# A change to a kernel

A Trainium2 kernel in Tile. Each change is traced through the code before it is run; then its result is given, and at the end why.

## The inputs

From the reference program:

~~~python
D_MODEL = 1024
BATCH = 1
SEQ = 512
DEPTH = 2
MLA_HEADS = 8
MLA_NOPE = 64
MLA_ROPE = 32
MLA_V = 64
Q_LORA = 384
KV_LORA = 256
MLA_WIDTH = MLA_HEADS * MLA_V
DIL_PAIRS = ((128, 1), (512, 4), (2048, 16))
DIL_GROUPS = 3
DIL_HEADS = 8
DIL_HD = 64
DIL_WIDTH = DIL_HEADS * DIL_HD
ROT_DIM = DIL_HD // 4
MIX_WIDTH = MLA_WIDTH + DIL_WIDTH
ROPE_THETA = 500000.0
Q_BLOCK = 128
EPS = 1e-6
IN_SPLITS = (Q_LORA, KV_LORA, MLA_ROPE, MLA_WIDTH, 3 * DIL_GROUPS * DIL_WIDTH, DIL_WIDTH)
IN_WIDTH = Q_LORA + KV_LORA + MLA_ROPE + MLA_WIDTH + 3 * DIL_GROUPS * DIL_WIDTH + DIL_WIDTH
kernel_name = "hymba_mla_dilated_window_encoder"
_drawn_inputs = setup_inputs
def setup_inputs(seed: int = 0) -> dict:
    key = jax.random.key(seed)
    ks = jax.random.split(key, 10)
    f32 = jnp.float32
    x = jax.random.normal(ks[0], (BATCH, SEQ, D_MODEL), f32)
    norm_g = 1.0 + 0.02 * jax.random.normal(ks[1], (DEPTH, D_MODEL), f32)
    w_in = jax.random.normal(ks[2], (DEPTH, D_MODEL, IN_WIDTH), f32) * D_MODEL ** -0.5
    q_norm_g = 1.0 + 0.02 * jax.random.normal(ks[3], (DEPTH, Q_LORA), f32)
    kv_norm_g = 1.0 + 0.02 * jax.random.normal(ks[4], (DEPTH, KV_LORA), f32)
    w_uq = jax.random.normal(ks[5], (DEPTH, Q_LORA, MLA_HEADS * (MLA_NOPE + MLA_ROPE)), f32) * Q_LORA ** -0.5
    w_ukv = jax.random.normal(ks[6], (DEPTH, KV_LORA, MLA_HEADS * (MLA_NOPE + MLA_V)), f32) * KV_LORA ** -0.5
    w_out = jax.random.normal(ks[7], (DEPTH, MIX_WIDTH, D_MODEL), f32) * MIX_WIDTH ** -0.5
    final_g = 1.0 + 0.02 * jax.random.normal(ks[8], (D_MODEL,), f32)
    return {"x": x, "norm_g": norm_g, "w_in": w_in, "q_norm_g": q_norm_g, "kv_norm_g": kv_norm_g,
            "w_uq": w_uq, "w_ukv": w_ukv, "w_out": w_out, "final_g": final_g}
def setup_inputs(seed=0):
    import zlib
    import numpy as np
    out = dict(_drawn_inputs(seed))
    spreads = {}
    factors = {'norm_g': 8.0, 'q_norm_g': 8.0, 'kv_norm_g': 8.0, 'final_g': 2.999}
    for name, (base, spread) in spreads.items():
        noise = np.random.default_rng([zlib.crc32(name.encode()), seed]).standard_normal(out[name].shape)
        drawn = base * np.exp(spread * noise) if base else spread * noise
        out[name] = __import__('jax').numpy.asarray(drawn.astype(out[name].dtype))
    for name, factor in factors.items():
        out[name] = (out[name] * factor).astype(out[name].dtype)
    return out
~~~

## The kernel

This version passes the check below. Parts that the changes do not touch are left out, as marked.

~~~python
from contextlib import ExitStack
import concourse.bass as bass
import concourse.tile as tile
from concourse import bass_utils, mybir
from concourse.masks import make_identity
F32 = mybir.dt.float32
FR = mybir.dt.float32r
AF = mybir.ActivationFunctionType
ALU = mybir.AluOpType
AX = mybir.AxisListType
S = 512
D = 1024
DEPTH = 2
EPS = 1e-6
BIG = -1e30
Q0, KV0, KR0, GA0, DQ0, GB0 = 0, 384, 640, 672, 1184, 5792
NG = 13
AHEAD, RATE, LAG, CAP = 4, 9.0, 3.0, 9.0
STEP = 2
LG, LP, LD, LM, LC, LN = 4.0, 1.5, 6.0, 4.5, 4.0, 5.0
SHUF = [i + 8 if i < 8 else i - 8 if i < 16 else i for i in range(32)]
def forward_order():
    dk = lambda u: [("dqk", u, 0), ("dqk", u, 1)]
    r = [("ckv", 0), ("ckv", 1), ("cq", 0), ("cq", 1), ("cq", 2), ("kr", 0)]
    r += [("v", 0, 0)] + dk(0) + [("mv", 0), ("muk", 0), ("muq", 0)] + dk(1) + [("muq", 1)]
    r += [("v", 1, 0)] + dk(2) + [("muk", 1), ("muq", 2), ("ga", 0)] + dk(3) + [("muq", 3)]
    r += [("v", 2, 0)] + dk(4) + [("ga", 1), ("mv", 1), ("muk", 2), ("muq", 4)] + dk(5) + [("muq", 5), ("gb", 0)]
    r += [("v", 0, 1), ("muk", 3), ("muq", 6), ("ga", 2)] + dk(6) + [("muq", 7), ("gb", 1)] + dk(7) + [("ga", 3)]
    r += [("v", 1, 1)] + dk(8) + dk(9) + [("v", 2, 1)] + dk(10) + dk(11) + [("gb", 2), ("gb", 3)]
    return r
def unit(u):
    return u % 6 // 2, 2 * (u // 6) + u % 2
def plan():
    t = []
    for task in ORDER:
        n = {"v": 4, "mv": 1, "muk": 1, "muq": 1}.get(task[0], 2)
        t += [task + (i,) for i in range(n)]
    for n in range(8):
        t += [("wo", n, i) for i in range(2)]
    return t
ORDER = forward_order()
PLAN = plan()
WCOLS = {"muk": 256, "muq": 384}
def F(a):
    return a.bitcast(F32)
class Weave:
    def __init__(self, rate, cap):
        self.rate, self.cap = rate, cap
        self.done, self.clock = {}, 0.0
    def ready(self, needs, lagged=True):
        return all(n in self.done and (not lagged or self.clock >= self.done[n] + lag) for n, lag in needs)
    def run(self, main, sides):
        main, sides = list(main), [list(s) for s in sides]
        cur, act, after = None, [None] * len(sides), [0.0] * len(sides)
# ... lines 55 to 102 left out
def hybrid_encoder(ctx, tc, xT, wst, gains, tables, masks, out):
    nc = tc.nc
    PSUM = bass.MemoryType.PSUM
    const = ctx.enter_context(tc.tile_pool(name="const", bufs=1))
    sb = ctx.enter_context(tc.tile_pool(name="sb", bufs=1))
    ps = ctx.enter_context(tc.tile_pool(name="ps", bufs=1, space=PSUM))
    dram = ctx.enter_context(tc.tile_pool(name="dram", bufs=1, space=bass.MemoryType.DRAM))
    uid = [0]
    def t(shape, dtype, tag, bufs):
        uid[0] += 1
        return sb.tile(shape, dtype, name=f"{tag}_{uid[0]}", tag=tag, bufs=bufs)
    def hl():
        return t([128, 2, S], FR, "hl", 15)
    def ogt():
        return t([128, S], F32, "og", 6)
    def xl():
        return t([128, S], F32, "xl", 3)
    def tmp():
        return t([128, S], F32, "tmp", 6)
    def sm(n, tag):
        return t([128, n], F32, "sm" + tag, 2)
    def psum(tag, bufs):
        uid[0] += 1
        return ps.tile([128, S], F32, name=f"{tag}_{uid[0]}", tag=tag, bufs=bufs)
    def acc():
        return psum("acc", 3)
    def sco():
        return psum("sco", 2)
    def tra():
        return psum("tra", 2)
    def pvo():
        return psum("pvo", 1)
    ident = const.tile([128, 128], F32, name="ident")
    make_identity(nc, ident)
    ones = const.tile([128, 2], F32, name="ones")
    nc.vector.memset(ones, 1.0)
    gn = const.tile([128, 2 * NG + 8], F32, name="gn")
    nc.sync.dma_start(gn, gains)
    msk = const.tile([128, 768], F32, name="msk")
    csq = const.tile([128, S], F32, name="csq")
    kbd = const.tile([128, 2, 2, S], FR, name="kbd")
    kml = [const.tile([128, 2, S], FR, name=f"kml{i}") for i in range(2)]
    x1d = dram.tile([D, S], F32, name="x1d")
    queue = [(l, i) for l in range(DEPTH) for i in range(len(PLAN))]
    ready = {}
    emitted = [0]
    def prefetch(upto):
        while emitted[0] < min(upto, len(queue)):
            l, i = queue[emitted[0]]
            c = WCOLS.get(PLAN[i][0], 512)
            raw = t([128, 512], F32, "wraw", 3)
            nc.sync.dma_start(raw[:, :c], wst[l * len(PLAN) + i, :, :c])
            w = t([128, 2, 512], FR, "whl", 5)
            nc.scalar.copy(w[:, 0, :c], raw[:, :c])
            nc.vector.tensor_tensor(w[:, 1, :c], raw[:, :c], F(w[:, 0, :c]), op=ALU.subtract)
            ready[(l,) + PLAN[i]] = w
            emitted[0] += 1
    used = [0]
    def weight(*key):
        used[0] += 1
        prefetch(used[0] + AHEAD)
        return ready.pop(key)
    def split(dst_hi, dst_lo, src):
        nc.scalar.copy(dst_hi, src)
        nc.vector.tensor_tensor(dst_lo, src, F(dst_hi), op=ALU.subtract)
    def rsqrt(y, m, n):
        z = sm(16, "z")
        nc.scalar.activation(y, m, AF.Ln)
        nc.scalar.activation(y, y, AF.Exp, scale=-0.5)
        nc.vector.tensor_tensor(z[:, :n], y, y, op=ALU.mult)
        nc.vector.tensor_tensor(z[:, :n], z[:, :n], m, op=ALU.mult)
        nc.vector.tensor_scalar(z[:, :n], z[:, :n], -0.5, 1.5, op0=ALU.mult, op1=ALU.add)
        nc.vector.tensor_tensor(y, y, z[:, :n], op=ALU.mult)
    def bcast(cols):
        b = tra()
        for i in range(4):
            nc.tensor.transpose(b[:, 128 * i:128 * i + 128], cols(i), ident)
        return b
    def triple(a, w, h, first, last):
        nc.tensor.matmul(a, w[:, 0], h[:, 0], start=first, stop=False)
        nc.tensor.matmul(a, w[:, 0], h[:, 1], start=False, stop=False)
        nc.tensor.matmul(a, w[:, 1], h[:, 0], start=False, stop=last)
    def quads(a, w, hs, k0, n):
        for k, hk in enumerate(hs, k0):
            triple(a, w[:, :, 128 * (k % 4):128 * (k % 4) + 128], hk, k == 0, k == n - 1)
        return 0.65 * len(hs)
    def sumsq_cols(sq, both):
        c = tra()
        for i in range(4):
            nc.tensor.matmul(c[:, i:i + 1], sq[:, 128 * i:128 * i + 128], ones[:, 0:1], start=True, stop=True)
        if both:
            for i in range(4):
                nc.tensor.matmul(c[:, 4 + i:5 + i], sq[:, i::4], ones[:, 0:1], start=True, stop=True)
        return c
    class Layer:
        pass
    def add_square(L, x):
        q = tmp()
        nc.scalar.activation(q, x, AF.Square)
        if L.ss is None:
            L.ss = q
        else:
            nc.gpsimd.tensor_tensor(L.ss, L.ss, q, op=ALU.add)
    def take_x(L, k, x):
        hk = hl()
        nc.scalar.mul(hk[:, 0], x, L.g(k))
        nc.vector.scalar_tensor_tensor(hk[:, 1], x, L.g(k), F(hk[:, 0]), op0=ALU.mult, op1=ALU.subtract)
        L.h.append(hk)
        add_square(L, x)
    layers = []
    for l in range(DEPTH):
        L = Layer()
        L.l, L.h, L.ss = l, [], None
        L.g = lambda j, l=l: gn[:, NG * l + j:NG * l + j + 1]
        L.raw, L.lat, L.gate, L.v, L.mv, L.q, L.og, L.st, L.p, L.mla = ({} for _ in range(10))
        L.mo, L.do = [None] * 4, [None] * 4
        layers.append(L)
    Z = Layer()
    Z.ss, Z.x = None, []
    for k in range(8):
        x = ogt() if k < 6 else xl()
        nc.sync.dma_start(x, xT[128 * k:128 * k + 128])
        take_x(layers[0], k, x)
        if k == 1:
            prefetch(2)
    nc.sync.dma_start(csq, tables[3])
    nc.sync.dma_start(msk, masks)
    nc.gpsimd.memset(F(kbd), 0.0)
    def norm(L):
        cols = sumsq_cols(L.ss, True)
        rms = t([128, 8], F32, "rms", 1)
        L.rst = t([128, 8], F32, "rst", 1)
        nc.vector.tensor_scalar(rms, cols[:, 0:8], 1.0 / D, EPS, op0=ALU.mult, op1=ALU.add)
        rsqrt(L.rst, rms, 8)
        L.r2 = t([128, 4], F32, "r2", 1)
        nc.vector.tensor_tensor(L.r2, L.rst[:, 0:4], L.rst[:, 0:4], op=ALU.mult)
        yield 0.0, LN
        L.rb = t([128, S], F32, "rb", 1)
        nc.scalar.copy(L.rb, bcast(lambda i: L.rst[:, i:i + 1].to_broadcast([128, 128])))
        L.cd, L.sd, L.csk = t([128, S], F32, "cd", 1), t([128, S], F32, "sd", 1), tmp()
        for j, tb in enumerate((L.cd, L.sd, L.csk)):
            nc.sync.dma_start(tb, tables[j])
            nc.vector.tensor_tensor(tb, tb, L.rb, op=ALU.mult)
        yield 0.4, LN
    def half_chunks(L, key):
        a = acc()
        for i in range(2):
            w = weight(L.l, *key, i)
            for j in range(0, 4, STEP):
                cost = quads(a, w, L.h[4 * i + j:4 * i + j + STEP], 4 * i + j, 8)
                if i == 0 or j + STEP < 4:
                    yield cost, 0.0
        return a
    def latent_chunk(L, name, c):
        a = yield from half_chunks(L, (name, c))
        r = ogt()
        nc.scalar.copy(r, a)
        q = tmp()
        nc.scalar.activation(q, r, AF.Square)
        if c == 0:
            L.raw[name] = [r]
            L.raw[name, "sq"] = q
        else:
            L.raw[name].append(r)
            s = L.raw[name, "sq"]
            nc.gpsimd.tensor_tensor(s, s, q, op=ALU.add)
        yield 0.65 * STEP, 0.0
    def latent(L, name, n, g0):
        c4 = sumsq_cols(L.raw.pop((name, "sq")), False)
        m = sm(4, "m")
        y = sm(4, "y")
        nc.vector.tensor_tensor(m, c4[:, 0:4], L.r2, op=ALU.mult)
        nc.vector.tensor_scalar(m, m, 1.0 / (128 * n), EPS, op0=ALU.mult, op1=ALU.add)
        rsqrt(y, m, 4)
        nc.vector.tensor_tensor(y, y, L.rst[:, 0:4], op=ALU.mult)
        yield 0.0, LN
        b = bcast(lambda i: y[:, i:i + 1].to_broadcast([128, 128]))
        L.lat[name] = []
        for c, r in enumerate(L.raw.pop(name)):
            f = tmp()
            nc.vector.scalar_tensor_tensor(f, r, L.g(g0 + c), b, op0=ALU.mult, op1=ALU.mult)
            d = hl()
            split(d[:, 0], d[:, 1], f)
            L.lat[name].append(d)
        yield 0.4, LN
    def rope_key(L):
        a = yield from half_chunks(L, ("kr", 0))
        ta, tb = tmp(), tmp()
        nc.vector.tensor_tensor(ta[64:128], a[0:64], L.csk[0:64], op=ALU.mult)
        nc.vector.tensor_tensor(tb[64:128], a[64:128], L.csk[64:128], op=ALU.mult)
        nc.vector.tensor_tensor(ta[64:128], ta[64:128], tb[64:128], op=ALU.add)
        for kt in kml:
            split(kt[64:128, 0], kt[64:128, 1], ta[64:128])
        yield 0.65 * STEP, 0.0
    def gate(L, name, p):
        a = yield from half_chunks(L, (name, p))
        z = tmp()
        nc.vector.tensor_tensor(z, a, L.rb, op=ALU.mult)
        g = t([128, S], F32, "gate", 2)
        nc.scalar.activation(g, z, AF.Tanh, scale=0.5)
        nc.vector.scalar_tensor_tensor(g, g, 1.0, z, op0=ALU.add, op1=ALU.mult)
        L.gate[name, p] = g
        yield 0.65 * STEP, 0.0
    def gated(o, g):
        f = tmp()
        nc.vector.scalar_tensor_tensor(f, o, 0.5, g, op0=ALU.mult, op1=ALU.mult)
        d = hl()
        split(d[:, 0], d[:, 1], f)
        return d
    def merge_rows(bank, o, a, where):
        r, q = slice(64 * a, 64 * a + 64), slice(64 - 64 * a, 128 - 64 * a)
        s2 = tmp()
        nc.scalar.copy(s2[r], bank[q])
        for dst, src in where:
            nc.vector.tensor_tensor(dst(o)[r], src(bank)[r], src(s2)[r], op=ALU.add)
# ... lines 318 to 321 left out
        pt = t([128, 2, S], FR, "pt", 2)
        split(pt[:, 0], pt[:, 1], b)
        return pt
    full = [(lambda o: o, lambda b: b)]
    def mla_values(L, half):
        w = weight(L.l, "mv", half, 0)
        ckv = L.lat["ckv"]
# ... lines 329 to 362 left out
    def mla_scores(L, hd, hq):
# ... lines 364 to 366 left out
        o, lc, nm = L.mla[p]
        q, kt = L.q["m", hd], kml[a]
        for qb in (2 * hq, 2 * hq + 1):
            s = sco()
            triple(s, q[:, :, 128 * qb:128 * qb + 128], kt, True, True)
            nc.vector.tensor_reduce(nm[:, qb, a:a + 1], s, axis=AX.X, op=ALU.max, negate=True)
            pt = t([128, S], F32, "p", 8)
            nc.scalar.activation(pt, s, AF.Exp, bias=nm[:, qb, a:a + 1], scale=1.0, accum_out=lc[:, qb, a:a + 1])
            L.p["m", hd, qb] = pt
        yield 1.3, 1.0
    def mla_head(L, hd):
        p, a = hd // 2, hd % 2
        o, lc, nm = L.mla[p]
# ... lines 380 to 394 left out
            if hq == 1:
                merge_rows(pv, o, a, full)
            yield 0.9, LP
        if a == 1:
            nc.vector.reciprocal(lc, lc)
    def expand(cols):
        ex = tmp()
        nc.scalar.copy(ex.rearrange("p (b a d) -> p b a d", b=4, a=2), cols.unsqueeze(3).to_broadcast([128, 4, 2, 64]))
        return ex
    def mla_out(L, p):
        o, lc, nm = L.mla.pop(p)
        ex = expand(lc)
        yield 0.0, LC
        b = bcast(lambda i: ex[:, 128 * i:128 * i + 128])
        nc.vector.tensor_tensor(o, o, b, op=ALU.mult)
        L.mo[p] = gated(o, L.gate.pop(("ga", p)))
        yield 0.4, 2.0
    def dil_values(L, g, half):
        banks = [acc(), acc()]
        for i in range(4):
# ... lines 415 to 437 left out
    def rope(L, a, order):
        t1, u = tmp(), tmp()
        nc.vector.stream_shuffle(u, a, SHUF)
        nc.vector.tensor_tensor(t1, a, L.cd, op=ALU.mult)
        nc.gpsimd.tensor_tensor(u, u, L.sd, op=ALU.mult)
        if order == "nat":
            nc.vector.tensor_tensor(t1, t1, u, op=ALU.add)
            return t1
        f = tmp()
        if order == "res":
            v = lambda x: x.rearrange("p (t r) -> p t r", r=4)
            nc.vector.tensor_tensor(f.rearrange("p (r t) -> p t r", r=4), v(t1), v(u), op=ALU.add)
        else:
            v = lambda x: x.rearrange("p (b c) -> p b c", c=64)
            nc.vector.tensor_tensor(v(f)[:, 0:2], v(t1)[:, 0:8:7], v(u)[:, 0:8:7], op=ALU.add)
            nc.vector.tensor_tensor(v(f)[:, 2:8], v(t1)[:, 1:7], v(u)[:, 1:7], op=ALU.add)
        return f
    def dil_qk(L, u, qk):
        g, p = unit(u)
        a = yield from half_chunks(L, ("dqk", u, qk))
        if qk == 0:
            f = rope(L, a, "res" if g else "rot")
            q = t([128, 2, S], FR, "q", 3)
            split(q[:, 0], q[:, 1], f)
            L.q["d", u] = q
        else:
            f = rope(L, a, "res" if g else "nat")
            for i in range(2):
                r = slice(64 * i, 64 * i + 64)
                split(kbd[r, 0, i], kbd[r, 1, i], f[r])
        yield 0.65 * STEP, 0.0
    def chunked(x):
        return x.rearrange("p (b c) -> p b c", c=64)
    unrotate = [(lambda o: chunked(o)[:, 0:8:7], lambda b: chunked(b)[:, 0:2]),
                (lambda o: chunked(o)[:, 1:7], lambda b: chunked(b)[:, 2:8])]
    def near_scores(L, u, part):
        g, p = unit(u)
        q = L.q["d", u]
        if part == 0:
            L.st[p, 0] = t([128, 4, 4], F32, "st0", 3)
        st = L.st[p, 0]
        for i in (2 * part, 2 * part + 1):
            s = sco()
            c = slice(128 * i, 128 * i + 128)
            if i:
                ks = [kbd[:, lo, :, 128 * (i - 1):128 * (i + 1)] for lo in range(2)]
                so = s.rearrange("p (a x) -> p a x", a=2)
            else:
                ks = [kbd[:, lo].rearrange("p a (c x) -> p a c x", c=4)[:, :, 0:4:3] for lo in range(2)]
                so = s.rearrange("p (a c x) -> p a c x", a=2, c=2)
            nc.tensor.matmul(so, q[:, 0, c], ks[0], start=True, stop=False)
            nc.tensor.matmul(so, q[:, 0, c], ks[1], start=False, stop=False)
            nc.tensor.matmul(so, q[:, 1, c], ks[0], start=False, stop=True)
            m = msk[:, 0:256] if i else msk[:, 256:512]
            pt = t([128, S], F32, "p", 8)
            for a in range(2):
# ... lines 494 to 498 left out
                nc.scalar.activation(pa, pa, AF.Exp, bias=st[:, i, a:a + 1], scale=-1.0,
                                     accum_out=st[:, i, 2 + a:3 + a])
            L.p["d", u, i] = pt
        yield 1.3, 1.0
    def near_out(L, u):
        g, p = unit(u)
        v = L.v[g, p]
# ... lines 506 to 525 left out
        L.og[p, g] = o
    def far_scores(L, u, part):
        g, p = unit(u)
        q = L.q["d", u]
        if g == 1 and part == 0:
            L.st[p, 1] = t([128, 4, 8], F32, "st1", 3)
        st, off = L.st[p, 1], 4 * (g - 1)
        m = msk[:, 512 + 128 * (g - 1):640 + 128 * (g - 1)]
        for rp in (part,):
            s = sco()
            pt = t([128, S], F32, "p", 8)
# ... lines 537 to 580 left out
                    nc.vector.tensor_copy(dst, src)
            yield 0.65, LP
        L.og[p, g] = o
    def combine(L, p):
        rws = []
        for which, w in ((0, 4), (1, 8)):
            st = L.st.pop((p, which))
            rows = tra()
            for i in range(4):
                nc.tensor.transpose(rows[0:w, 128 * i:128 * i + 128], st[:, i], ident)
            rw = tmp()[0:w]
            if which == 0:
                for dst, src in unrotate:
                    nc.scalar.copy(dst(rw), src(rows[0:w]))
            else:
                nc.scalar.copy(rw.rearrange("p (t r) -> p r t", r=4), rows[0:w].rearrange("p (r t) -> p r t", r=4))
            rws.append((rw, w))
        yield 0.9, LC
        nat = tra()
        n3 = nat[:, 0:48].rearrange("p (b x) -> p b x", b=4)
        for which, (rw, w) in enumerate(rws):
            for i in range(4):
                nc.tensor.transpose(n3[:, i, 4 * which:4 * which + w], rw[:, 128 * i:128 * i + 128], ident[0:w, 0:w])
        ns = t([128, 48], F32, "ns", 1)
        nc.vector.tensor_copy(ns, nat[:, 0:48])
        n4 = ns.rearrange("p (b g k a) -> p b k g a", b=4, g=3, k=2)
        ngm, ngl = n4[:, :, 0], n4[:, :, 1]
        mm = t([128, 4, 2], F32, "mm", 1)
        nc.vector.tensor_reduce(mm, ngm.rearrange("p b g a -> p b a g"), axis=AX.X, op=ALU.min)
        e = t([128, 4, 3, 2], F32, "e", 1)
        nc.vector.tensor_tensor(e, mm.unsqueeze(2).to_broadcast([128, 4, 3, 2]), ngm, op=ALU.subtract)
        nc.scalar.activation(e, e, AF.Exp)
        el = t([128, 4, 3, 2], F32, "el", 1)
        nc.vector.tensor_tensor(el, e, ngl, op=ALU.mult)
        ls = t([128, 4, 2], F32, "ls", 1)
        nc.vector.tensor_reduce(ls, el.rearrange("p b g a -> p b a g"), axis=AX.X, op=ALU.add)
        nc.vector.reciprocal(ls, ls)
        nc.vector.tensor_tensor(e, e, ls.unsqueeze(2).to_broadcast([128, 4, 3, 2]), op=ALU.mult)
        exs = [expand(e[:, :, gg]) for gg in range(3)]
        yield 0.5, 2 * LC
        os = [L.og.pop((p, gg)) for gg in range(3)]
        for gg in range(3):
            b = bcast(lambda i: exs[gg][:, 128 * i:128 * i + 128])
            nc.vector.tensor_tensor(os[gg], os[gg], b, op=ALU.mult)
            if gg < 2:
                yield 0.45, 0.5
        nc.gpsimd.tensor_tensor(os[0], os[0], os[1], op=ALU.add)
        nc.vector.tensor_tensor(os[0], os[0], os[2], op=ALU.add)
        L.do[p] = gated(os[0], L.gate.pop(("gb", p)))
        yield 0.45, 0.5
    def out_part(L, n, part):
        ms = L.mo + L.do
        if part == 0:
            L.wo[n] = (acc(), [weight(L.l, "wo", n, i) for i in range(2)])
            a, w = L.wo[n]
            quads(a, w[0], ms[0:4], 0, 8)
            quads(a, w[1], ms[4:6], 4, 8)
            yield 3.9, 0.0
            return
        a, w = L.wo.pop(n)
        quads(a, w[1], ms[6:8], 6, 8)
        last = L.l + 1 == DEPTH
        x = xl()
        nc.sync.dma_start(x, (xT if L.l == 0 else x1d)[128 * n:128 * n + 128])
        y = ogt() if last and n < 6 else x
        nc.vector.tensor_tensor(y, x, a, op=ALU.add)
        if last:
            add_square(Z, y)
            Z.x.append(y)
        else:
            nc.sync.dma_start(x1d[128 * n:128 * n + 128], y)
            take_x(layers[L.l + 1], n, y)
        yield 1.3, 0.0
    main, nline, sline, tline, cline = ([] for _ in range(5))
    for L in layers:
        l = L.l
        L.wo = {}
        k = lambda *a: (l,) + a
        now = lambda *labels: [(x, 0.0) for x in labels]
        later = lambda *labels: [(x, LAG) for x in labels]
        task = lambda line, label, needs, f, *a: line.append((label, needs, lambda f=f, L=L, a=a: f(L, *a)))
        task(nline, k("norm"), later(k("ckv", 0)), norm)
        task(nline, k("lckv"), later(k("ckv", 1), k("norm")), latent, "ckv", 2, 11)
        task(nline, k("lcq"), later(k("cq", 2), k("norm")), latent, "cq", 3, 8)
        for o in ORDER:
            kind, a = o[0], o[1:]
            if kind in ("ckv", "cq"):
                task(main, k(*o), [], latent_chunk, kind, a[0])
            elif kind == "kr":
                task(main, k(*o), now(k("norm")), rope_key)
            elif kind in ("ga", "gb"):
# ... lines 672 to 683 left out
        at = {o: i for i, o in enumerate(ORDER)}
        att = []
# ... lines 686 to 690 left out
        for u in range(12):
            g, p = unit(u)
            i = at["dqk", u, 1]
            att.append((i, ("d", u), [k("dqk", u, 0), k("dqk", u, 1), k("v", g, p // 2)],
                        far_scores if g else near_scores, far_out if g else near_out))
            if g == 2:
                att.append((max(i, at["gb", p]) + 0.5, ("do", p), [k("gb", p)], None, combine))
        before = [[], []]
        parts = {("mo", p): [k("o", "m", 2 * p + 1)] for p in range(4)}
        parts.update({("do", p): [k("o", "d", 6 * (p // 2) + 2 * g + p % 2) for g in range(3)] for p in range(4)})
        for _, (what, n), needs, scores, f in sorted(att, key=lambda x: x[0]):
            if scores:
                task(sline, k("s0", what, n), [(x, LD if what == "d" else LM) for x in needs], scores, n, 0)
                task(sline, k("s", what, n), now(*before[0]), scores, n, 1)
                task(tline, k("o", what, n), [(k("s", what, n), LG)], f, n)
                before = [before[1], [("t", l, what, n)]]
            else:
                task(cline, k(what, n), later(*needs, *parts[what, n]), f, n)
        early = [k("mo", p) for p in range(4)] + [k("do", 0), k("do", 1)]
        late = early + [k("do", 2), k("do", 3)]
        for n in range(3):
            task(main, k("wp", n), now(*early), out_part, n, 0)
        for n in range(8):
            if n >= 3:
                task(main, k("wp", n), now(*late), out_part, n, 0)
            task(main, k("wo", n), now(*late), out_part, n, 1)
    Weave(RATE, CAP).run(main, [nline, sline, tline, cline])
    cols = sumsq_cols(Z.ss, False)
    rms = t([128, 4], F32, "fm", 1)
    rst = t([128, 4], F32, "fr", 1)
    nc.vector.tensor_scalar(rms, cols[:, 0:4], 1.0 / D, EPS, op0=ALU.mult, op1=ALU.add)
    rsqrt(rst, rms, 4)
    b = bcast(lambda i: rst[:, i:i + 1].to_broadcast([128, 128]))
    for k in range(8):
        nc.vector.scalar_tensor_tensor(Z.x[k], Z.x[k], gn[:, 2 * NG + k:2 * NG + k + 1], b,
                                       op0=ALU.mult, op1=ALU.mult)
        nc.sync.dma_start(out[128 * k:128 * k + 128], Z.x[k])
def weight_tiles(w_in, w_uq, w_ukv, w_out):
    import numpy as np
    def kmajor(w, k0, kn, cols):
        return w[128 * k0:128 * (k0 + kn)][:, cols].reshape(kn, 128, len(cols)).transpose(1, 0, 2).reshape(128, -1)
    r = np.arange
    swap = np.concatenate([r(16, 32), r(16)])
    tiles = []
    for l in range(DEPTH):
        for key in PLAN:
            kind = key[0]
            if kind in ("ckv", "cq", "kr", "ga", "gb", "dqk"):
                i = key[-1]
                if kind == "kr":
                    cols = KR0 + np.concatenate([swap, swap, r(32), r(32)])
                elif kind == "dqk":
                    g, p = unit(key[1])
                    cols = DQ0 + 1536 * g + 512 * key[2] + 128 * p + r(128)
                else:
# ... lines 746 to 763 left out
    return np.ascontiguousarray(np.stack([pad(m) for m in tiles]))
def constants():
    import numpy as np
    def rope(dim):
        e = np.arange(0, dim, 2, dtype=np.float32) / np.float32(dim)
        inv = np.float32(1.0) / np.power(500000.0, e.astype(np.float64)).astype(np.float32)
        ang = (np.arange(S, dtype=np.float32)[None, :] * inv[:, None]).astype(np.float64)
        return np.cos(ang).astype(np.float32), np.sin(ang).astype(np.float32)
    cm, sm = rope(32)
    cdd, sdd = rope(16)
    one, zero = np.ones((48, S), np.float32), np.zeros((48, S), np.float32)
    cd = np.concatenate([cdd, cdd, one] * 2)
    sd = np.concatenate([-sdd, sdd, zero] * 2)
    c32, s32 = np.concatenate([cm, cm]), np.concatenate([-sm, sm])
    csk = np.concatenate([s32, s32, c32, c32])
    csq = np.concatenate([np.ones((64, S), np.float32), c32, s32]) * np.float32(96 ** -0.5)
    tables = np.stack([cd, sd, csk, csq]).astype(np.float32)
    p, x = np.arange(128)[:, None], np.arange(256)[None, :]
    y = x[:, :128]
    ok = [(x - p >= 0) & (x - p <= 128),
          np.abs(np.where(p < 64, p, 384 + p) - np.where(x < 128, x, 256 + x)) <= 64,
          np.abs(p - y) <= 64, p % 4 == y % 4]
    masks = np.where(np.concatenate(ok, axis=1), 0.0, BIG).astype(np.float32)
    return tables, masks
def kernel(**inputs):
# ... lines 789 to 791 left out
    cols = lambda g: g.reshape(-1, 128).T
# ... lines 793 to 803 left out
    args = [nc.dram_tensor(n, v.shape, mybir.dt.from_np(v.dtype), kind="ExternalInput").ap() for n, v in arrays.items()]
    args.append(nc.dram_tensor("out_0_dram", (D, S), F32, kind="ExternalOutput").ap())
# ... lines 806 to 810 left out
~~~

## The check

Each version is built for the chip and then run in the instruction-level simulator with its race detector on. The run must end, and the outputs must be finite and agree with the reference within bounds. A version can fail by a data race, a semaphore race, a deadlock, NaN or inf, wrong values, a read of memory that it has not written, or a refusal by the build. The simulator fills memory that was never written with NaN and refuses most reads of bytes that still belong to an earlier tile. Tile gives a tile its slot at its first write; tiles of one tag take their slots in the order in which the code first writes them, while other ready work may be reordered; a deadlock over slots is found when the kernel is built.

## Change 1, to the kernel above

~~~diff
--- before.py
+++ after.py
@@ -21,7 +21,7 @@
 SHUF = [i + 8 if i < 8 else i - 8 if i < 16 else i for i in range(32)]
 def forward_order():
     dk = lambda u: [("dqk", u, 0), ("dqk", u, 1)]
-    r = [("ckv", 0), ("ckv", 1), ("cq", 0), ("cq", 1), ("cq", 2), ("kr", 0)]
+    r = [("ckv",), ("cq", 0), ("cq", 1), ("cq", 2), ("kr",)]
     r += [("v", 0, 0)] + dk(0) + [("mv", 0), ("muk", 0), ("muq", 0)] + dk(1) + [("muq", 1)]
     r += [("v", 1, 0)] + dk(2) + [("muk", 1), ("muq", 2), ("ga", 0)] + dk(3) + [("muq", 3)]
     r += [("v", 2, 0)] + dk(4) + [("ga", 1), ("mv", 1), ("muk", 2), ("muq", 4)] + dk(5) + [("muq", 5), ("gb", 0)]
@@ -33,11 +33,12 @@
 def plan():
     t = []
     for task in ORDER:
-        n = {"v": 4, "mv": 1, "muk": 1, "muq": 1}.get(task[0], 2)
-        t += [task + (i,) for i in range(n)]
+        n = {"v": 4, "mv": 1, "muk": 1, "muq": 1, "kr": 1}.get(task[0], 2)
+        t += [("ckv", c, i) for i in range(2) for c in range(2)] if task[0] == "ckv" else [task + (i,) for i in range(n)]
     for n in range(8):
         t += [("wo", n, i) for i in range(2)]
     return t
+TOGETHER = ((0, 1), (2,), (3,))
 ORDER = forward_order()
 PLAN = plan()
 WCOLS = {"muk": 256, "muq": 384}
@@ -138,7 +139,7 @@
     nc.vector.memset(ones, 1.0)
     gn = const.tile([128, 2 * NG + 8], F32, name="gn")
     nc.sync.dma_start(gn, gains)
-    msk = const.tile([128, 768], F32, name="msk")
+    msk = const.tile([128, 640], F32, name="msk")
     csq = const.tile([128, S], F32, name="csq")
     kbd = const.tile([128, 2, 2, S], FR, name="kbd")
     kml = [const.tile([128, 2, S], FR, name=f"kml{i}") for i in range(2)]
@@ -152,11 +153,19 @@
             c = WCOLS.get(PLAN[i][0], 512)
             raw = t([128, 512], F32, "wraw", 3)
             nc.sync.dma_start(raw[:, :c], wst[l * len(PLAN) + i, :, :c])
-            w = t([128, 2, 512], FR, "whl", 5)
-            nc.scalar.copy(w[:, 0, :c], raw[:, :c])
-            nc.vector.tensor_tensor(w[:, 1, :c], raw[:, :c], F(w[:, 0, :c]), op=ALU.subtract)
+            w = wtile(l, PLAN[i])
+            hi, lo, src = w[:, 0, :c], w[:, 1, :c], raw[:, :c]
+            if PLAN[i][0] == "kr":
+                v = w.rearrange("p l n -> p (l n)").rearrange("p (k l n) -> p k l n", l=2, n=64)
+                hi, lo, src = v[:, :, 0], v[:, :, 1], src.rearrange("p (k n) -> p k n", n=64)
+            nc.scalar.copy(hi, src)
+            nc.vector.tensor_tensor(lo, src, F(hi), op=ALU.subtract)
             ready[(l,) + PLAN[i]] = w
             emitted[0] += 1
+    def wtile(l, key):
+        if l + 1 == DEPTH and key[0] == "wo" and key[1] > 4:
+            return hl()
+        return t([128, 2, 512], FR, "whl", 5)
     used = [0]
     def weight(*key):
         used[0] += 1
@@ -208,7 +217,6 @@
         nc.scalar.mul(hk[:, 0], x, L.g(k))
         nc.vector.scalar_tensor_tensor(hk[:, 1], x, L.g(k), F(hk[:, 0]), op0=ALU.mult, op1=ALU.subtract)
         L.h.append(hk)
-        add_square(L, x)
     layers = []
     for l in range(DEPTH):
         L = Layer()
@@ -218,13 +226,18 @@
         L.mo, L.do = [None] * 4, [None] * 4
         layers.append(L)
     Z = Layer()
-    Z.ss, Z.x = None, []
+    Z.ss = None
+    nc.scalar.activation(ones[:, 1:2], ones[:, 0:1], AF.Exp)
+    xs = []
     for k in range(8):
         x = ogt() if k < 6 else xl()
         nc.sync.dma_start(x, xT[128 * k:128 * k + 128])
+        xs.append(x)
         take_x(layers[0], k, x)
-        if k == 1:
-            prefetch(2)
+        if k in (0, 4):
+            prefetch(emitted[0] + 2)
+    for x in xs:
+        add_square(layers[0], x)
     nc.sync.dma_start(csq, tables[3])
     nc.sync.dma_start(msk, masks)
     nc.gpsimd.memset(F(kbd), 0.0)
@@ -253,8 +266,7 @@
                 if i == 0 or j + STEP < 4:
                     yield cost, 0.0
         return a
-    def latent_chunk(L, name, c):
-        a = yield from half_chunks(L, (name, c))
+    def keep_latent(L, name, c, a):
         r = ogt()
         nc.scalar.copy(r, a)
         q = tmp()
@@ -266,7 +278,22 @@
             L.raw[name].append(r)
             s = L.raw[name, "sq"]
             nc.gpsimd.tensor_tensor(s, s, q, op=ALU.add)
+    def latent_chunk(L, name, c):
+        a = yield from half_chunks(L, (name, c))
+        keep_latent(L, name, c, a)
         yield 0.65 * STEP, 0.0
+    def latent_pair(L):
+        a = [acc(), acc()]
+        for i in range(2):
+            w = [weight(L.l, "ckv", c, i) for c in range(2)]
+            for k in range(4 * i, 4 * i + 4):
+                for c in range(2):
+                    quads(a[c], w[c], L.h[k:k + 1], k, 8)
+                if k < 7:
+                    yield 1.3, 0.0
+        for c in range(2):
+            keep_latent(L, "ckv", c, a[c])
+        yield 1.3, 0.0
     def latent(L, name, n, g0):
         c4 = sumsq_cols(L.raw.pop((name, "sq")), False)
         m = sm(4, "m")
@@ -286,14 +313,24 @@
             L.lat[name].append(d)
         yield 0.4, LN
     def rope_key(L):
-        a = yield from half_chunks(L, ("kr", 0))
-        ta, tb = tmp(), tmp()
+        a = acc()
+        w = weight(L.l, "kr", 0).rearrange("p l n -> p (l n)")
+        for k in range(8):
+            for lo in range(2):
+                nc.tensor.matmul(a, w[:, 128 * k:128 * k + 128], L.h[k][:, lo], start=k == 0 and lo == 0,
+                                 stop=k == 7 and lo == 1)
+            if k == 3:
+                yield 1.7, 0.0
+        ta, tb, tc_ = tmp(), tmp(), tmp()
         nc.vector.tensor_tensor(ta[64:128], a[0:64], L.csk[0:64], op=ALU.mult)
         nc.vector.tensor_tensor(tb[64:128], a[64:128], L.csk[64:128], op=ALU.mult)
         nc.vector.tensor_tensor(ta[64:128], ta[64:128], tb[64:128], op=ALU.add)
+        nc.scalar.copy(tb[64:96], ta[96:128])
+        nc.scalar.copy(tb[96:128], ta[64:96])
+        nc.vector.tensor_tensor(tc_[64:128], ta[64:128], tb[64:128], op=ALU.add)
         for kt in kml:
-            split(kt[64:128, 0], kt[64:128, 1], ta[64:128])
-        yield 0.65 * STEP, 0.0
+            split(kt[64:128, 0], kt[64:128, 1], tc_[64:128])
+        yield 1.7, 0.0
     def gate(L, name, p):
         a = yield from half_chunks(L, (name, p))
         z = tmp()
@@ -371,7 +408,10 @@
             triple(s, q[:, :, 128 * qb:128 * qb + 128], kt, True, True)
             nc.vector.tensor_reduce(nm[:, qb, a:a + 1], s, axis=AX.X, op=ALU.max, negate=True)
             pt = t([128, S], F32, "p", 8)
-            nc.scalar.activation(pt, s, AF.Exp, bias=nm[:, qb, a:a + 1], scale=1.0, accum_out=lc[:, qb, a:a + 1])
+            l1 = lc[:, qb, a:a + 1]
+            nc.scalar.activation(pt, s, AF.Exp, bias=nm[:, qb, a:a + 1], scale=1.0, accum_out=l1)
+            nc.vector.reciprocal(l1, l1)
+            nc.gpsimd.tensor_scalar(pt, pt, l1, 0.0, op0=ALU.mult, op1=ALU.add)
             L.p["m", hd, qb] = pt
         yield 1.3, 1.0
     def mla_head(L, hd):
@@ -395,20 +435,13 @@
             if hq == 1:
                 merge_rows(pv, o, a, full)
             yield 0.9, LP
-        if a == 1:
-            nc.vector.reciprocal(lc, lc)
     def expand(cols):
         ex = tmp()
         nc.scalar.copy(ex.rearrange("p (b a d) -> p b a d", b=4, a=2), cols.unsqueeze(3).to_broadcast([128, 4, 2, 64]))
         return ex
     def mla_out(L, p):
-        o, lc, nm = L.mla.pop(p)
-        ex = expand(lc)
-        yield 0.0, LC
-        b = bcast(lambda i: ex[:, 128 * i:128 * i + 128])
-        nc.vector.tensor_tensor(o, o, b, op=ALU.mult)
-        L.mo[p] = gated(o, L.gate.pop(("ga", p)))
-        yield 0.4, 2.0
+        L.mo[p] = gated(L.mla.pop(p)[0], L.gate.pop(("ga", p)))
+        yield 0.0, 0.0
     def dil_values(L, g, half):
         banks = [acc(), acc()]
         for i in range(4):
@@ -458,36 +491,52 @@
         if qk == 0:
             f = rope(L, a, "res" if g else "rot")
             q = t([128, 2, S], FR, "q", 3)
-            split(q[:, 0], q[:, 1], f)
+            if g:
+                split(q[:, 0], q[:, 1], f)
+            else:
+                for i in range(2):
+                    hi, lo = slice(64 * i, 64 * i + 64), slice(64 - 64 * i, 128 - 64 * i)
+                    nc.scalar.copy(q[hi, i], f[hi])
+                    nc.vector.tensor_tensor(q[lo, i], f[hi], F(q[hi, i]), op=ALU.subtract)
             L.q["d", u] = q
         else:
             f = rope(L, a, "res" if g else "nat")
+            if g == 1 and p % 2 == 0:
+                nc.gpsimd.memset(F(kbd[64:128, :, 0]), 0.0)
+                nc.gpsimd.memset(F(kbd[0:64, :, 1]), 0.0)
             for i in range(2):
                 r = slice(64 * i, 64 * i + 64)
                 split(kbd[r, 0, i], kbd[r, 1, i], f[r])
+                if g == 0:
+                    nc.gpsimd.tensor_scalar(kbd[64 - 64 * i:128 - 64 * i, :, i], F(kbd[r, :, i]), 1.0, 0.0,
+                                            op0=ALU.mult, op1=ALU.add)
         yield 0.65 * STEP, 0.0
     def chunked(x):
         return x.rearrange("p (b c) -> p b c", c=64)
     unrotate = [(lambda o: chunked(o)[:, 0:8:7], lambda b: chunked(b)[:, 0:2]),
                 (lambda o: chunked(o)[:, 1:7], lambda b: chunked(b)[:, 2:8])]
+    def stat(L, p, which):
+        ps = next(x for x in TOGETHER if p in x)
+        if (ps, which) not in L.st:
+            L.st[ps, which] = t([128, 4, 4 * (1 + which) * len(ps)], F32, f"st{which}{len(ps)}", 2)
+        w = 4 * (1 + which)
+        return L.st[ps, which][:, :, w * (p - ps[0]):w * (p - ps[0]) + w]
     def near_scores(L, u, part):
         g, p = unit(u)
         q = L.q["d", u]
-        if part == 0:
-            L.st[p, 0] = t([128, 4, 4], F32, "st0", 3)
-        st = L.st[p, 0]
+        st = stat(L, p, 0)
         for i in (2 * part, 2 * part + 1):
             s = sco()
             c = slice(128 * i, 128 * i + 128)
-            if i:
-                ks = [kbd[:, lo, :, 128 * (i - 1):128 * (i + 1)] for lo in range(2)]
-                so = s.rearrange("p (a x) -> p a x", a=2)
-            else:
-                ks = [kbd[:, lo].rearrange("p a (c x) -> p a c x", c=4)[:, :, 0:4:3] for lo in range(2)]
-                so = s.rearrange("p (a c x) -> p a c x", a=2, c=2)
-            nc.tensor.matmul(so, q[:, 0, c], ks[0], start=True, stop=False)
-            nc.tensor.matmul(so, q[:, 0, c], ks[1], start=False, stop=False)
-            nc.tensor.matmul(so, q[:, 1, c], ks[0], start=False, stop=True)
+            for a in range(2):
+                so = s[:, 256 * a:256 * a + 256]
+                if i:
+                    ks = [kbd[:, lo, a, 128 * (i - 1):128 * (i + 1)] for lo in range(2)]
+                else:
+                    ks = [kbd[:, lo, a].rearrange("p (c x) -> p c x", c=4)[:, 0:4:3] for lo in range(2)]
+                    so = so.rearrange("p (c x) -> p c x", c=2)
+                nc.tensor.matmul(so, q[:, a, c], ks[0], start=True, stop=False)
+                nc.tensor.matmul(so, q[:, a, c], ks[1], start=False, stop=True)
             m = msk[:, 0:256] if i else msk[:, 256:512]
             pt = t([128, S], F32, "p", 8)
             for a in range(2):
@@ -499,7 +548,7 @@
                 nc.scalar.activation(pa, pa, AF.Exp, bias=st[:, i, a:a + 1], scale=-1.0,
                                      accum_out=st[:, i, 2 + a:3 + a])
             L.p["d", u, i] = pt
-        yield 1.3, 1.0
+        yield 0.9, 1.0
     def near_out(L, u):
         g, p = unit(u)
         v = L.v[g, p]
@@ -527,10 +576,8 @@
     def far_scores(L, u, part):
         g, p = unit(u)
         q = L.q["d", u]
-        if g == 1 and part == 0:
-            L.st[p, 1] = t([128, 4, 8], F32, "st1", 3)
-        st, off = L.st[p, 1], 4 * (g - 1)
-        m = msk[:, 512 + 128 * (g - 1):640 + 128 * (g - 1)]
+        st, off = stat(L, p, 1), 4 * (g - 1)
+        m = msk[:, 64:192] if g == 1 else msk[:, 512:640]
         for rp in (part,):
             s = sco()
             pt = t([128, S], F32, "p", 8)
@@ -581,10 +628,11 @@
                     nc.vector.tensor_copy(dst, src)
             yield 0.65, LP
         L.og[p, g] = o
-    def combine(L, p):
+    def combine(L, ps):
+        n = len(ps)
         rws = []
-        for which, w in ((0, 4), (1, 8)):
-            st = L.st.pop((p, which))
+        for which, w in ((0, 4 * n), (1, 8 * n)):
+            st = L.st.pop((ps, which))
             rows = tra()
             for i in range(4):
                 nc.tensor.transpose(rows[0:w, 128 * i:128 * i + 128], st[:, i], ident)
@@ -597,37 +645,58 @@
             rws.append((rw, w))
         yield 0.9, LC
         nat = tra()
-        n3 = nat[:, 0:48].rearrange("p (b x) -> p b x", b=4)
+        n3 = nat[:, 0:48 * n].rearrange("p (b n x) -> p b n x", b=4, n=n)
         for which, (rw, w) in enumerate(rws):
             for i in range(4):
-                nc.tensor.transpose(n3[:, i, 4 * which:4 * which + w], rw[:, 128 * i:128 * i + 128], ident[0:w, 0:w])
-        ns = t([128, 48], F32, "ns", 1)
-        nc.vector.tensor_copy(ns, nat[:, 0:48])
-        n4 = ns.rearrange("p (b g k a) -> p b k g a", b=4, g=3, k=2)
+                nc.tensor.transpose(n3[:, i, :, 4 * which:4 + 8 * which], rw[:, 128 * i:128 * i + 128], ident[0:w, 0:w])
+        ns = t([128, 96], F32, "ns", 1)[:, 0:48 * n]
+        nc.vector.tensor_copy(ns, nat[:, 0:48 * n])
+        n4 = ns.rearrange("p (b g k a) -> p b k g a", g=3, k=2, a=2)
         ngm, ngl = n4[:, :, 0], n4[:, :, 1]
-        mm = t([128, 4, 2], F32, "mm", 1)
+        full = [128, 4 * n, 3, 2]
+        mm = t([128, 8, 2], F32, "mm", 1)[:, 0:4 * n]
         nc.vector.tensor_reduce(mm, ngm.rearrange("p b g a -> p b a g"), axis=AX.X, op=ALU.min)
-        e = t([128, 4, 3, 2], F32, "e", 1)
-        nc.vector.tensor_tensor(e, mm.unsqueeze(2).to_broadcast([128, 4, 3, 2]), ngm, op=ALU.subtract)
+        e = t([128, 8, 3, 2], F32, "e", 1)[:, 0:4 * n]
+        nc.vector.tensor_tensor(e, mm.unsqueeze(2).to_broadcast(full), ngm, op=ALU.subtract)
         nc.scalar.activation(e, e, AF.Exp)
-        el = t([128, 4, 3, 2], F32, "el", 1)
+        el = t([128, 8, 3, 2], F32, "el", 1)[:, 0:4 * n]
         nc.vector.tensor_tensor(el, e, ngl, op=ALU.mult)
-        ls = t([128, 4, 2], F32, "ls", 1)
+        ls = t([128, 8, 2], F32, "ls", 1)[:, 0:4 * n]
         nc.vector.tensor_reduce(ls, el.rearrange("p b g a -> p b a g"), axis=AX.X, op=ALU.add)
         nc.vector.reciprocal(ls, ls)
-        nc.vector.tensor_tensor(e, e, ls.unsqueeze(2).to_broadcast([128, 4, 3, 2]), op=ALU.mult)
-        exs = [expand(e[:, :, gg]) for gg in range(3)]
-        yield 0.5, 2 * LC
-        os = [L.og.pop((p, gg)) for gg in range(3)]
-        for gg in range(3):
-            b = bcast(lambda i: exs[gg][:, 128 * i:128 * i + 128])
-            nc.vector.tensor_tensor(os[gg], os[gg], b, op=ALU.mult)
-            if gg < 2:
-                yield 0.45, 0.5
-        nc.gpsimd.tensor_tensor(os[0], os[0], os[1], op=ALU.add)
-        nc.vector.tensor_tensor(os[0], os[0], os[2], op=ALU.add)
-        L.do[p] = gated(os[0], L.gate.pop(("gb", p)))
-        yield 0.45, 0.5
+        nc.vector.tensor_tensor(e, e, ls.unsqueeze(2).to_broadcast(full), op=ALU.mult)
+        e5 = e.rearrange("p (b n) g a -> p b n g a", n=n)
+        for j, p in enumerate(ps):
+            exs = [expand(e5[:, :, j, gg]) for gg in range(3)]
+            yield 0.25, (1 if j else 2) * LC
+            os = [L.og.pop((p, gg)) for gg in range(3)]
+            for gg in range(3):
+                b = bcast(lambda i: exs[gg][:, 128 * i:128 * i + 128])
+                nc.vector.tensor_tensor(os[gg], os[gg], b, op=ALU.mult)
+                if gg < 2:
+                    yield 0.45, 0.5
+            nc.gpsimd.tensor_tensor(os[0], os[0], os[1], op=ALU.add)
+            nc.vector.tensor_tensor(os[0], os[0], os[2], op=ALU.add)
+            L.do[p] = gated(os[0], L.gate.pop(("gb", p)))
+            yield 0.45, 0.5
+    def out_add(L, n, a, c, last):
+        if n not in L.x:
+            x = xl()
+            nc.sync.dma_start(x, (xT if L.l == 0 else x1d)[128 * n:128 * n + 128])
+            L.x[n] = (x, ogt() if last and n < 6 else x)
+        x, y = L.x[n]
+        nc.vector.tensor_tensor(y[:, c], x[:, c], a, op=ALU.add)
+        if last:
+            q = tmp()
+            nc.scalar.activation(q[:, c], y[:, c], AF.Square)
+            if n == 0:
+                Z.ss = q
+            else:
+                nc.gpsimd.tensor_tensor(Z.ss[:, c], Z.ss[:, c], q[:, c], op=ALU.add)
+            return
+        nc.sync.dma_start(x1d[128 * n:128 * n + 128], y)
+        take_x(layers[L.l + 1], n, y)
+        add_square(layers[L.l + 1], y)
     def out_part(L, n, part):
         ms = L.mo + L.do
         if part == 0:
@@ -639,33 +708,53 @@
             return
         a, w = L.wo.pop(n)
         quads(a, w[1], ms[6:8], 6, 8)
-        last = L.l + 1 == DEPTH
-        x = xl()
-        nc.sync.dma_start(x, (xT if L.l == 0 else x1d)[128 * n:128 * n + 128])
-        y = ogt() if last and n < 6 else x
-        nc.vector.tensor_tensor(y, x, a, op=ALU.add)
-        if last:
-            add_square(Z, y)
-            Z.x.append(y)
-        else:
-            nc.sync.dma_start(x1d[128 * n:128 * n + 128], y)
-            take_x(layers[L.l + 1], n, y)
+        out_add(L, n, a, slice(0, S), L.l + 1 == DEPTH)
         yield 1.3, 0.0
+    def out_half(L, n, half):
+        ms = L.mo + L.do
+        if half == 0:
+            L.wo[n] = [weight(L.l, "wo", n, i) for i in range(2)]
+        w = L.wo[n]
+        c = slice(256 * half, 256 * half + 256)
+        a = acc()[:, 0:256]
+        for k in range(8):
+            triple(a, w[k // 4][:, :, 128 * (k % 4):128 * (k % 4) + 128], ms[k][:, :, c], k == 0, k == 7)
+        out_add(L, n, a, c, True)
+        yield 2.6, 0.0
+    def final(L, half):
+        c = slice(256 * half, 256 * half + 256)
+        cols = tra()
+        for i in range(2):
+            j = 2 * half + i
+            nc.tensor.matmul(cols[:, i:i + 1], Z.ss[:, 128 * j:128 * j + 128], ones[:, 0:1], start=True, stop=True)
+        rms, rst = sm(2, "fm"), sm(2, "fr")
+        nc.vector.tensor_scalar(rms, cols[:, 0:2], 1.0 / D, EPS, op0=ALU.mult, op1=ALU.add)
+        rsqrt(rst, rms, 2)
+        yield 0.4, 3.0
+        b = tra()
+        for i in range(2):
+            nc.tensor.transpose(b[:, 128 * i:128 * i + 128], rst[:, i:i + 1].to_broadcast([128, 128]), ident)
+        for n in range(8):
+            y = L.x[n][1]
+            nc.vector.scalar_tensor_tensor(y[:, c], y[:, c], gn[:, 2 * NG + n:2 * NG + n + 1], b[:, 0:256],
+                                           op0=ALU.mult, op1=ALU.mult)
+            nc.sync.dma_start(out[128 * n:128 * n + 128, c], y[:, c])
+        yield 0.2, 0.0
     main, nline, sline, tline, cline = ([] for _ in range(5))
     for L in layers:
         l = L.l
-        L.wo = {}
+        L.wo, L.x = {}, {}
         k = lambda *a: (l,) + a
         now = lambda *labels: [(x, 0.0) for x in labels]
         later = lambda *labels: [(x, LAG) for x in labels]
         task = lambda line, label, needs, f, *a: line.append((label, needs, lambda f=f, L=L, a=a: f(L, *a)))
-        task(nline, k("norm"), later(k("ckv", 0)), norm)
-        task(nline, k("lckv"), later(k("ckv", 1), k("norm")), latent, "ckv", 2, 11)
+        task(nline, k("norm"), later(k("ckv")), norm)
+        task(nline, k("lckv"), later(k("ckv"), k("norm")), latent, "ckv", 2, 11)
         task(nline, k("lcq"), later(k("cq", 2), k("norm")), latent, "cq", 3, 8)
         for o in ORDER:
             kind, a = o[0], o[1:]
             if kind in ("ckv", "cq"):
-                task(main, k(*o), [], latent_chunk, kind, a[0])
+                task(main, k(*o), [], *((latent_chunk, "cq", a[0]) if a else (latent_pair,)))
             elif kind == "kr":
                 task(main, k(*o), now(k("norm")), rope_key)
             elif kind in ("ga", "gb"):
@@ -693,11 +782,13 @@
             i = at["dqk", u, 1]
             att.append((i, ("d", u), [k("dqk", u, 0), k("dqk", u, 1), k("v", g, p // 2)],
                         far_scores if g else near_scores, far_out if g else near_out))
-            if g == 2:
-                att.append((max(i, at["gb", p]) + 0.5, ("do", p), [k("gb", p)], None, combine))
+        for tg in TOGETHER:
+            last = [u for u in range(12) if unit(u) == (2, tg[-1])][0]
+            i = max([at["dqk", last, 1]] + [at["gb", p] for p in tg])
+            att.append((i + 0.5, ("do", tg), [k("gb", p) for p in tg], None, combine))
         before = [[], []]
         parts = {("mo", p): [k("o", "m", 2 * p + 1)] for p in range(4)}
-        parts.update({("do", p): [k("o", "d", 6 * (p // 2) + 2 * g + p % 2) for g in range(3)] for p in range(4)})
+        parts.update({("do", tg): [k("o", "d", u) for u in range(12) if unit(u)[1] in tg] for tg in TOGETHER})
         for _, (what, n), needs, scores, f in sorted(att, key=lambda x: x[0]):
             if scores:
                 task(sline, k("s0", what, n), [(x, LD if what == "d" else LM) for x in needs], scores, n, 0)
@@ -706,25 +797,22 @@
                 before = [before[1], [("t", l, what, n)]]
             else:
                 task(cline, k(what, n), later(*needs, *parts[what, n]), f, n)
-        early = [k("mo", p) for p in range(4)] + [k("do", 0), k("do", 1)]
-        late = early + [k("do", 2), k("do", 3)]
+        early = [k("mo", p) for p in range(4)] + [k("do", tg) for tg in TOGETHER[:1]]
+        late = early + [k("do", tg) for tg in TOGETHER[1:]]
         for n in range(3):
             task(main, k("wp", n), now(*early), out_part, n, 0)
-        for n in range(8):
-            if n >= 3:
-                task(main, k("wp", n), now(*late), out_part, n, 0)
+        for n in range(3):
             task(main, k("wo", n), now(*late), out_part, n, 1)
+        if l + 1 < DEPTH:
+            for n in range(3, 8):
+                task(main, k("wp", n), [], out_part, n, 0)
+                task(main, k("wo", n), [], out_part, n, 1)
+        else:
+            for half in range(2):
+                for n in range(3, 8):
+                    task(main, k("wh", n, half), [], out_half, n, half)
+                task(cline, k("fin", half), later(k("wh", 7, half)), final, half)
     Weave(RATE, CAP).run(main, [nline, sline, tline, cline])
-    cols = sumsq_cols(Z.ss, False)
-    rms = t([128, 4], F32, "fm", 1)
-    rst = t([128, 4], F32, "fr", 1)
-    nc.vector.tensor_scalar(rms, cols[:, 0:4], 1.0 / D, EPS, op0=ALU.mult, op1=ALU.add)
-    rsqrt(rst, rms, 4)
-    b = bcast(lambda i: rst[:, i:i + 1].to_broadcast([128, 128]))
-    for k in range(8):
-        nc.vector.scalar_tensor_tensor(Z.x[k], Z.x[k], gn[:, 2 * NG + k:2 * NG + k + 1], b,
-                                       op0=ALU.mult, op1=ALU.mult)
-        nc.sync.dma_start(out[128 * k:128 * k + 128], Z.x[k])
 def weight_tiles(w_in, w_uq, w_ukv, w_out):
     import numpy as np
     def kmajor(w, k0, kn, cols):
@@ -735,11 +823,11 @@
     for l in range(DEPTH):
         for key in PLAN:
             kind = key[0]
-            if kind in ("ckv", "cq", "kr", "ga", "gb", "dqk"):
+            if kind == "kr":
+                tiles.append(kmajor(w_in[l], 0, 8, KR0 + np.concatenate([r(32), swap])))
+            elif kind in ("ckv", "cq", "ga", "gb", "dqk"):
                 i = key[-1]
-                if kind == "kr":
-                    cols = KR0 + np.concatenate([swap, swap, r(32), r(32)])
-                elif kind == "dqk":
+                if kind == "dqk":
                     g, p = unit(key[1])
                     cols = DQ0 + 1536 * g + 512 * key[2] + 128 * p + r(128)
                 else:
@@ -775,14 +863,14 @@
     cd = np.concatenate([cdd, cdd, one] * 2)
     sd = np.concatenate([-sdd, sdd, zero] * 2)
     c32, s32 = np.concatenate([cm, cm]), np.concatenate([-sm, sm])
-    csk = np.concatenate([s32, s32, c32, c32])
+    csk = np.concatenate([c32, s32, c32, s32])
     csq = np.concatenate([np.ones((64, S), np.float32), c32, s32]) * np.float32(96 ** -0.5)
     tables = np.stack([cd, sd, csk, csq]).astype(np.float32)
     p, x = np.arange(128)[:, None], np.arange(256)[None, :]
     y = x[:, :128]
     ok = [(x - p >= 0) & (x - p <= 128),
           np.abs(np.where(p < 64, p, 384 + p) - np.where(x < 128, x, 256 + x)) <= 64,
-          np.abs(p - y) <= 64, p % 4 == y % 4]
+          p % 4 == y % 4]
     masks = np.where(np.concatenate(ok, axis=1), 0.0, BIG).astype(np.float32)
     return tables, masks
 def kernel(**inputs):
~~~

### Trace

1. Hunks in order.
- `ORDER`/`PLAN`: ckv becomes one task with four tiles, kr one tile; `TOGETHER` groups pairs 0 and 1.
- `msk` shrinks to 640 columns.
- `prefetch`/`wtile`: packed kr weight; late `wo` tiles use tag `hl`.
- Startup: Exp on `ones[:, 1:2]`, squares deferred.
- `latent_pair`, `rope_key`: two open acc banks; three tmps.
- `mla_scores`, `mla_out`: P is normalised before PV.
- `dil_qk`, `near_scores`: hi/lo stacked on partitions for g=0.
- `stat`, `combine`: joint statistics for pairs.
- `out_add`, `out_half`, `final`: tail by column halves.
- Task tables and host arrays follow.

2. Weight order. `PLAN` for ckv is (c0,i0), (c1,i0), (c0,i1), (c1,i1). `latent_pair` asks `weight(L.l, "ckv", c, i)` with i outer and c inner, the same order. With `AHEAD` 4, `prefetch(used[0] + AHEAD)` has emitted each key before `ready.pop`. Startup emits two at k=0 and two at k=4. Each bank gets start at k=0 and stop at k=7, and the two groups are in separate acc tiles. This closes.

3. Startup. x0..x5 take six `og` slots and x6, x7 two of three `xl`. Deferred squares keep all eight alive, and eight fit. `ones[:, 1:2]` becomes e, but every matmul reads `ones[:, 0:1]`. No wrong value follows.

4. Packed kr. Is the layout consistent? `kmajor(w_in[l], 0, 8, ...)` gives 8 x 64 = 512 columns. The tile is viewed as k=8, l=2, n=64, so columns 128k..128k+127 hold hi then lo, all 1024 written. PSUM rows 0-63 sum hi·(h_hi+h_lo) and rows 64-127 sum lo·(h_hi+h_lo). Multiplied by `csk` = c,s,c,s and added, `ta[64:96]` is x·c and `ta[96:128]` is swap·s. The two scalar copies exchange the halves and `tc_` holds the rotated key in both. The old columns swap,swap,x,x with s,s,c,c gave the same pair. Values agree up to the extra lo·lo term.

5. Tmp slots there. Of csk, the ckv and cq squares, ta, tb and tc_, at most 5 of 6 are live at once: csk is last read in the second product of `rope_key`, before tc_ is first written, so nothing waits on a seventh.

6. MLA. `accum_out=l1`, then `reciprocal(l1, l1)`, then the GpSimd `tensor_scalar` on SBUF `pt`. The operands are SBUF only, legal under the PSUM rule the Trainium skill gives for GpSimd (PSUM - Partial Sum Buffer). Each row of P is divided by its own sum, as the removed broadcast did later. `mla_head` and `mla_query` are partly left out; the printed removal takes away the second reciprocal.

7. Dilated near queries. For i=0, `q[0:64, 0]` is hi and `q[64:128, 0]` lo; for i=1 reversed. kbd gets `split` on rows r, then GpSimd copies both levels to the other half. So `kbd[:, 0, a]` holds k_hi twice and `kbd[:, 1, a]` k_lo twice; two matmuls give all four products. The vector subtract reads both inputs at the same start partition, so the two-quadrant hazard does not arise. The GpSimd copy shifts 64 partitions; the Trainium skill does not say that this is refused.

8. Stale off-diagonal rows for g≥1? Units run g=0 at u=0,1 and u=6,7. At u=2 and u=8 (g=1, p even) the memsets clear `kbd[64:128, :, 0]` and `kbd[0:64, :, 1]`, exactly the rows duplicated. u=3,4,5 write only the diagonal. The next layer starts at g=0. Closed.

9. Near banks. a=0 runs start/stop on columns 0-255, then a=1 starts in the same bank. By the skill, a start clears bits, not data, and the a=0 group is finished. The i=0 view has shape [128,2,128] on both sides.

10. Masks. `msk[:, 64:192]` has x=y+64, so 0≤x-p≤128 is |y-p|≤64, the removed mask. 256+256+128=640 agrees.

11. Combine. For n=2, w is 8 and 16. `n3[:, i, :, 0:4]` and `[4:12]` cover 4·2·12=96 columns, all that `ns` reads. Each group of 12 is g=3,k=2,a=2. The output AP is [128,2,4] against an 8-wide identity: 8 elements each side. Whether the builder wants equal ranks is not shown.

12. Slots of `gate` (2) and `og` (6). Gates run ga0, ga1, gb0, ga2, gb1. gb0 is kept until `combine((0,1))`; gb1 takes ga2's slot after mo2, which needs neither gb1 nor combine. For og, u0..u5 can all be alive until that combine, whereas earlier combine 0 freed three near gb0. Can u6's output block it? If `near_out(6)` is emitted before the combine's transposes, it holds pvo while waiting for og; later heads could fill pt (2) and tra (2), and combine needs tra. The lines of `near_out`, `mla_query` and `run` that fix claims and emission are left out, so no cycle is established. This stays open.

13. Tail weights. wo 3 and 4 are four `whl` tiles of five, kept over both halves. wo 5..7 are six `hl` plus eight `ms`: 14 of 15. Index (5,0) is emitted when wo(3,0) is used, after all `do` tiles exist.

14. Tail x. x3, x4, x5 fill `xl` (3) and are read again in half 1; x6 and x7 must wait. Cycle? acc(6,0) and acc(7,0) wait on x6, x7; acc(3,1) takes the third bank. `tensor_tensor(y[:, c], x[:, c], a)` for n=3 needs only that bank and y3, so it can go ahead of the blocked adds and frees x3. acc(4,1) then reuses that bank and frees x4 for x7. The delayed q tmps do not gate those adds. No cycle.

15. Final. Z.ss starts full width at n=0 through `slice(0, S)`. Half 0 is finished by `wh 7,0` before `fin 0`, and half 1 touches columns 256-511 only. y for n<6 uses six `og`. All output columns are written.

16. Space. msk loses 512 bytes; statistics and combine tiles add about 1 KiB. The total cannot be formed; growth is small.

17. Weighing. No arithmetic, ordering or coverage fault is certain. The riskiest new accesses are x6/x7 on three `xl` slots, closed by the half-1 add that frees x3, and og pressure around combine((0,1)), which hidden lines leave open. The forecast is a pass, with a slot deadlock as the main alternative.

Verdict before the run: it passes the check (chance of passing: 63 in 100).

### Result

The version passed the check.

## Why change 1 passed

A near version deadlocked:

~~~text
DeadlockException: Deadlock detected!
Tile whl_1858_10295 (needed by I-10296, InstTensorCopy from kernel.py::161) is waiting for a slot of tag 'whl' of pool 'sb' (bufs=5); all of that tag's slots are held by whl_1803_10055, whl_1805_10060, whl_1819_10122, whl_1821_10127, whl_1856_10290.
Tile xl_1880_10439 (needed by I-10440, InstDMACopy from kernel.py::685) is waiting for a slot of tag 'xl' of pool 'sb' (bufs=3); all of that tag's slots are held by xl_1860_10323, xl_1868_10365, xl_1876_10407.
[cut]
~~~

From that version to this one:

~~~diff
--- before.py
+++ after.py
@@ -164,5 +164,5 @@
             emitted[0] += 1
     def wtile(l, key):
-        if l + 1 == DEPTH and key[0] == "wo" and key[1] > 5:
+        if l + 1 == DEPTH and key[0] == "wo" and key[1] > 4:
             return hl()
         return t([128, 2, 512], FR, "whl", 5)
~~~

The most fragile place is the last layer's tail. `out_half` fetches both weight tiles at half 0 and reads the same `w = L.wo[n]` again at half 1, so each of n=3..7 keeps its pair through the whole of half 0. `if l + 1 == DEPTH and key[0] == "wo" and key[1] > 4:` leaves only n=3 and n=4 in `whl`, four of five slots. The six tiles of n=5..7 go to `hl` beside eight `ms` tiles, 14 of 15.

With `> 5` the pair of n=5 also needs `whl`: six long-lived tiles for five slots. The message shows this: `whl_1858_10295` waits while five tiles hold the tag. The message gives tile names only; likely these are the pairs of n=3 and n=4 plus the first tile of n=5.

Those four are freed only by half 1. Its first bank must follow three banks of half 0 in tag `acc`: n=5 lacks its second weight, and n=6, 7 await their `x`, as the waiting `xl_1880_10439` shows. That closes the likely cycle.

In this version n=5 finishes and frees a bank, so the half-1 add of n=3 releases an `xl` slot. The rule comes from the code's counts and the message.

The trace in hindsight. The forecast was right. Step 13 decided it, with four `whl` tiles of five and 14 `hl` of 15, together with step 14, which followed `xl` and `acc` until the half-1 add of n=3 frees `x3`. Both counts hold when recounted. Step 12 rested on left-out lines of `near_out`, `mla_query` and `run`; the pass settles its open doubt that u6's output could block `combine((0,1))`, since the build found no cycle. The build also accepted the rank question of step 11 and the 64-partition GpSimd copy of step 7; what a chip does with them is not run.

To carry over. When a tail is split into halves that reuse the same weights, count every weight tile kept across the first half against its tag's slots, and follow the accumulator and input slots that the second half needs before it can release them.
